# Transformer layer with two attention kinds and a product-key expert feed-forward

A Trainium2 kernel in Tile, and a series of changes to it. Each change is traced through the code, then its result is given.

The kernel takes four 128-token blocks through eight softmax heads and eight heads of a second kind, an output projection with layer norm, and a top-16 expert layer with a final norm. Blocks 0 and 1 fetch expert rows by indirect DMA from GpSimd into the pools `gat` and `g2`, and `gather_use` consumes them one at a time. Blocks 2 and 3 run densely over 128 chunks: TensorE multiplies `xf` with each `uT` chunk up to `LEAD` chunks ahead, ScalarE applies Gelu into `gl` tiles, VectorE multiplies in the gates, and `y_mm` accumulates split float32r products into four PSUM banks. Python generators interleave these streams, from block 3's softmax heads and block 1's second attention on inside `tc.manual_schedule()`. Semaphores follow from the tile accesses, and a tile whose tag has no free slot waits until an earlier tile of that tag has been read for the last time.

## The inputs

The reference program's inputs, by name, type and shape:

~~~text
x: float32 [1, 512, 1024]
w_in: float32 [1, 1024, 3072]
w_out: float32 [1, 1024, 1024]
ln1_g: float32 [1, 1024]
ln1_b: float32 [1, 1024]
peer_wq: float32 [1, 1024, 2048]
peer_sub_keys: float32 [1, 8, 2, 128, 128]
peer_u: float32 [1, 16384, 1024]
peer_v: float32 [1, 16384, 1024]
ln2_g: float32 [1, 1024]
ln2_b: float32 [1, 1024]
~~~

## The kernel

This version passes the check below. Parts that the changes do not touch are left out, as marked.

~~~python
from contextlib import ExitStack
from itertools import cycle
import numpy as np
import concourse.bass as bass
import concourse.tile as tile
from concourse import mybir
from concourse._compat import with_exitstack
F32 = mybir.dt.float32
F32R = mybir.dt.float32r
BF16 = mybir.dt.bfloat16
I32 = mybir.dt.int32
U32 = mybir.dt.uint32
AF = mybir.ActivationFunctionType
OP = mybir.AluOpType
AX = mybir.AxisListType
PSUM = bass.MemoryType.PSUM
P = 128
S = 512
D = 1024
KD = D // P
NT = S // P
HD = 64
NH = 8
PH = 8
TOPK = 16
NSEL = PH * TOPK
ALPHA = float(np.float32(2.0 ** 0.25))
EPS = 1e-5
NEG = -1.0e30
FMIN = -3.0e38
CUTS = [16, 8, 5, 4, 3, 2, 2, 2] + [1] * 8
OFFS = [sum(CUTS[:i]) for i in range(16)]
NCAND = sum(CUTS)
def make_consts():
# ... lines 35 to 54 left out
    small = np.concatenate([offs, doff, iota, np.arange(P, dtype=np.float32)])
    small = np.ascontiguousarray(np.broadcast_to(small[None, :], (P, 48 + P)).astype(np.float32))
    return {"c_cs": cs, "c_maska": mask_a, "c_maskb": mask_b, "c_tri": tri, "c_small": small,
            "c_ident": np.eye(P, dtype=np.float32)}
PARTS = (0,), (1, 2, 3)
SPAN = slice(0, P), slice(P, S)
ND = S - 2 * P
GRP = 16
NG32 = ND // GRP
CG = 8
TG = 4
LEAD = 30
KT = 6
MIXB = (5, 4, 2)
PRE0 = 64
QGATH = 3
QH = 2
PRE1 = 7
GSTEP = 24
GBUF = 3
GB1, GB2 = 5, 4
NG = 4 * P
GEND = P - 8
WBUF = 4
GST = 64
MAGIC = 12582912.0
PRE = 2 * P - 8
@with_exitstack
def build(ctx, nc, tc, a):
    def open_pool(stack, name, side, bufs=1, space=None):
        kw = {"space": space} if space is not None else {}
        return stack.enter_context(tc.tile_pool(name=name, bufs=bufs, side=side, **kw))
    const = open_pool(ctx, "const", "left")
    keep = open_pool(ctx, "keep", "left")
    ps_h = open_pool(ctx, "ps_h", "left", 2, PSUM)
    front = ctx.enter_context(ExitStack())
    ps_f = open_pool(front, "ps_f", "right", 1, PSUM)
    gat = open_pool(ctx, "gat", "right")
    rqs = ExitStack()
    rp = open_pool(rqs, "rp", "right")
    xsp = open_pool(rqs, "xsp", "right")
    wsp = open_pool(rqs, "wsp", "right")
    rq = open_pool(rqs, "rq", "right")
    wst = open_pool(ctx, "wst", "left", 2)
    qs = ExitStack()
    qkv = open_pool(qs, "qkv", "left")
    work = open_pool(qs, "work", "left", 2)
    qws = ExitStack()
    qw = open_pool(qws, "qw", "left")
    def high(pool, src, shape, nm, bufs=2):
        hi = pool.tile(shape, F32R, name=nm + "h", bufs=bufs)
        lo = pool.tile(shape, F32R, name=nm + "l", bufs=bufs)
        nc.scalar.activation(hi, src, AF.Copy)
        return hi, lo
    def low(src, parts):
        nc.vector.tensor_sub(parts[1], src, parts[0].bitcast(F32))
    def mm3(ps, ah, al, bh, bl, first, last, **kw):
        nc.tensor.matmul(ps, ah, bh, start=first, stop=False, **kw)
        nc.tensor.matmul(ps, ah, bl, start=False, stop=False, **kw)
        nc.tensor.matmul(ps, al, bh, start=False, stop=last, **kw)
    def wload(src, shape):
        w = wst.tile(shape, F32, name="w", bufs=WBUF)
        nc.sync.dma_start(w, src)
        parts = high(wsp, w, shape, "w")
        low(w, parts)
        return parts
    mm_banks = cycle(("m0", "m1", "m2"))
    def bank(nm):
        if nm == "mm":
            nm = next(mm_banks)
        return (ps_h if nm == "h" else ps_f).tile([P, 512], F32, name=nm, bufs=2 if nm == "h" else 1)
    def half_stats(r, st, i):
        nc.vector.bn_stats(st[:, i], r[:, i * 512:(i + 1) * 512])
    def stats_tile():
        return keep.tile([P, 2, 6], F32, name="st", bufs=4)
    def stats(st):
        s_ = stats_steps(st)
        next(s_)
        return next(s_)
    def stats_steps(st):
        mv = keep.tile([P, 2], F32, name="mv", bufs=2)
        nc.vector.bn_aggr(mv, st.rearrange("p a b -> p (a b)"))
        w = keep.tile([P, 4], F32, name="lw", bufs=2)
# ... lines 138 to 145 left out
        yield mv, w[:, 2:3]
    def transpose4(src, nm="tr"):
        tr = bank(nm).rearrange("p (j t) -> p j t", j=4)
        for j in range(4):
            nc.tensor.transpose(tr[:, j], src[:, j * P:(j + 1) * P], ident)
        return tr
    nc.scalar.preload_act_table_set("natural_log_exp_and_others")
    ones = const.tile([P, 1], F32, name="ones")
    nc.vector.memset(ones, 1.0)
    x2 = keep.tile([P, NT, D], F32, name="x2")
    gate0 = keep.tile([P, NSEL], F32, name="gate0")
    eidx = [[keep.tile([P, NSEL // 2], I32, name=f"eidx{t}{e}") for e in range(2)] for t in range(2)]
    hg = keep.tile([P, NSEL], F32, name="hg")
    gate1 = keep.tile([P, NSEL], F32, name="gate1")
    hg1 = keep.tile([P, NSEL], F32, name="hg1")
    gd = tc.dram_tile([P, P // CG - 1, NG32 - 1, CG, GRP], F32, name="gd")
    xh = xsp.tile([P, KD, S - P], F32R, name="x2h")
    xl = xsp.tile([P, KD, S - P], F32R, name="x2l")
    x0f = xsp.tile([P, KD, P], F32, name="x0f")
    o0f = xsp.tile([P, KD, P], F32, name="o0f")
    kA = qkv.tile([P, 4, S], F32, name="kA")
    kB = qkv.tile([P, 4, S], F32, name="kB")
    qA, qB = {}, {}
    v = qkv.tile([P, NT, D], F32, name="v")
    ident = const.tile([P, P], F32, name="c_ident")
    cs = qw.tile([P, NT, 32], F32, name="c_cs")
    small = const.tile([P, 48 + P], F32, name="c_small")
    iota = small[:, 48:]
    smallb = const.tile([P, 48], BF16, name="smallb")
    def xs(tb, k):
        sl = slice((tb - 1) * P, tb * P)
        return xh[:, k, sl], xl[:, k, sl]
    def split_x(k, t):
        nc.scalar.activation(xh[:, k], t, AF.Copy)
        nc.vector.tensor_sub(xl[:, k], t, xh[:, k].bitcast(F32))
    def rotary(q, tb):
        c_ = cs[:, tb, None, :]
        t1 = qw.tile([P, NH, 16], F32, name="t1")
        t2 = qw.tile([P, NH, 16], F32, name="t2")
        nc.vector.tensor_mul(t1, q[:, :, 0:16], c_[:, :, 0:16].to_broadcast([P, NH, 16]))
        nc.vector.tensor_mul(t2[:, :, 0:8], q[:, :, 8:16], c_[:, :, 16:24].to_broadcast([P, NH, 8]))
        nc.vector.tensor_mul(t2[:, :, 8:16], q[:, :, 0:8], c_[:, :, 24:32].to_broadcast([P, NH, 8]))
        nc.vector.tensor_add(q[:, :, 0:16], t1, t2)
    def turn(q, dst):
        tr = bank("tr").rearrange("p (j t) -> p j t", j=4)
        for j in range(4):
            nc.tensor.transpose(tr[:, j], q[:, 2 * j:2 * j + 2].rearrange("p h d -> p (h d)"), ident)
        nc.scalar.activation(dst, tr, AF.Copy)
    GROUPS = ("rot", kA, 1.0), ("tok", 0, 1.0), ("rot", qA, -0.125), ("t", kB, 1.0), ("tok", 512, 1.0), ("t", qB, 0.125)
    def target(g, pair):
        dst = GROUPS[g][1]
        if isinstance(dst, dict):
            dst[pair] = qkv.tile([P, 4, len(PARTS[pair]) * P], F32, name=f"q{'AB'[dst is qB]}{pair}")
            return dst[pair]
        return dst if isinstance(dst, int) else dst[:, :, SPAN[pair]]
    def place_tok(tb, kind, dst, scale, ps):
        if kind == "tok":
            nc.scalar.activation(v[:, tb, dst:dst + 512], ps, AF.Copy)
            return
        q = qw.tile([P, NH, HD], F32, name="q", bufs=2)
        nc.scalar.activation(q.rearrange("p h d -> p (h d)"), ps, AF.Copy, scale=scale)
        if kind == "rot":
            rotary(q, tb)
        turn(q, dst)
    def project_block0():
        for g, (kind, _, scale) in enumerate(GROUPS):
# ... lines 212 to 214 left out
            for i in range(4):
                ch, kq = (i // 2, i % 2) if kind == "t" else (0, i)
                w = wst.tile([P, kn, wd], F32, name="w", bufs=WBUF)
# ... lines 218 to 233 left out
    def project_in():
        tbs = PARTS[1]
        n = len(tbs)
        for g, (kind, _, scale) in enumerate(GROUPS):
# ... lines 238 to 240 left out
            for i in range(4):
                ch, kq = (i // 2, i % 2) if kind == "t" else (0, i)
                if g == 0:
                    for k in range(2):
                        t = qw.tile([P, 3 * P], F32, name="xt", bufs=2)
# ... lines 246 to 268 left out
    def group(tb):
        st = {"po": bank("h")}
        for n_ in ("nm", "z", "rz"):
            st[n_] = work.tile([P, NH], F32, name=n_, bufs=3)
        return st
    def head_a(tb, h, st, tag):
        n = (tb + 1) * P
        rows = slice((h % 2) * 64, (h % 2) * 64 + 64)
        ps = bank(tag)
        nc.tensor.matmul(ps[:, :n], qA[tb > 0][rows, h // 2, max(tb - 1, 0) * P:max(tb, 1) * P], kA[rows, h // 2, :n], start=True, stop=True)
        yield
        s_ = work.tile([P, 512], F32, name="su", bufs=5)
        nc.vector.tensor_tensor_reduce(s_[:, :n], ps[:, :n], maska[:, (3 - tb) * P:], 1.0, 3.0e38,
                                       op0=OP.add, op1=OP.min, accum_out=st["nm"][:, h:h + 1])
        yield
        nc.scalar.activation(s_[:, :n], s_[:, :n], AF.Exp, bias=st["nm"][:, h:h + 1], scale=-1.0, accum_out=st["z"][:, h:h + 1])
        yield
        tr = ps.rearrange("p (b t) -> p b t", b=4)
        for kb in range(tb + 1):
            nc.tensor.transpose(tr[:, kb], s_[:, kb * P:(kb + 1) * P], ident)
        yield
        pT = s_.rearrange("p (b t) -> p b t", b=4)
        if tb == 3:
            nc.vector.tensor_copy(pT, tr)
        else:
            nc.scalar.activation(pT[:, :tb + 1], tr[:, :tb + 1], AF.Copy)
        yield
        for kb in range(tb + 1):
            nc.tensor.matmul(st["po"][:, h * HD:(h + 1) * HD], pT[:, kb], v[:, kb, h * HD:(h + 1) * HD], start=kb == 0, stop=kb == tb)
        yield
    def head_b(tb, h, st, tag):
        n = (tb + 1) * P
        rows = slice((h % 2) * 64, (h % 2) * 64 + 64)
        ps = bank(tag).rearrange("p (b t) -> p b t", b=4)
        for kb in range(tb + 1):
            nc.tensor.matmul(ps[:, kb], kB[rows, h // 2, kb * P:(kb + 1) * P], qB[tb > 0][rows, h // 2, max(tb - 1, 0) * P:max(tb, 1) * P],
                             start=kb == 0, stop=False, skip_group_check=True)
        nc.tensor.matmul(ps[:, tb], identb, maskb, start=False, stop=True, skip_group_check=True)
        yield
        zf = ps.rearrange("p b t -> p (b t)")[:, :n]
        u = work.tile([P, 512], F32, name="su", bufs=5)
        nc.scalar.activation(u[:, :n], zf, AF.Abs)
        nc.scalar.activation(u[:, :n], u[:, :n], AF.Exp, scale=-1.0)
        nc.scalar.activation(u[:, :n], u[:, :n], AF.Ln, bias=ones)
        yield
        nc.vector.scalar_tensor_tensor(u[:, :n], zf, 0.0, u[:, :n], op0=OP.max, op1=OP.add)
        yield
        nc.tensor.matmul(zf, tri, u[:, :n], start=False, stop=tb == 0, skip_group_check=True)
        for j in range(1, tb + 1):
            nc.tensor.matmul(zf[:, :n - j * P], mones, u[:, j * P:n], start=False, stop=j == tb, skip_group_check=True)
        yield
        nc.scalar.activation(u[:, :n], zf, AF.Exp)
        yield
        at = u.rearrange("p (b t) -> p b t", b=4)
        for kb in range(tb + 1):
            nc.tensor.matmul(st["po"][:, h * HD:(h + 1) * HD], at[:, kb], v[:, kb, 512 + h * HD:512 + (h + 1) * HD], start=kb == 0, stop=kb == tb)
        yield
    def close_a(st):
        o = work.tile([P, 512], F32, name="o", bufs=3)
        nc.vector.reciprocal(st["rz"], st["z"])
        nc.vector.tensor_mul(o.rearrange("p (h d) -> p h d", h=NH), st["po"].rearrange("p (h d) -> p h d", h=NH), st["rz"][:, :, None].to_broadcast([P, NH, HD]))
        return o
    def close_b(st):
        o = work.tile([P, 512], F32, name="o", bufs=3)
        nc.scalar.activation(o, st["po"], AF.Copy)
        return o
    def heads(tb, done, one, close, k0):
        st = group(tb)
        for h in range(NH):
            for _ in one(tb, h, st, next(tags)):
                pass
            yield
        done.append((close(st), tb, k0))
    def heads_a(tb, done):
        return heads(tb, done, head_a, close_a, 0)
    def heads_b(tb, done):
        return heads(tb, done, head_b, close_b, 4)
    def xcol(tb, ks):
        return x1[:, ks] if tb == 1 else xf[:, ks, (tb - 2) * P:(tb - 1) * P]
    def place(done):
        for o, tb, k0 in done:
            tr = transpose4(o)
            if tb:
                nc.scalar.activation(xcol(tb, slice(k0, k0 + 4)), tr, AF.Copy)
                continue
            nc.scalar.activation(o0f[:, k0:k0 + 4], tr, AF.Copy)
        done.clear()
    def epilogue(kind, tb, st):
        o = (close_a if kind == "a" else close_b)(st)
        yield
        place([(o, tb, 0 if kind == "a" else 4)])
        yield
    def attend_a(tb):
        done = []
        yield from heads_a(tb, done)
        place(done)
    def attend_b(tb):
        done = []
        yield from heads_b(tb, done)
        place(done)
    def x0(ks):
        return x0f[:, ks]
    def until(main, side, ratio):
        n = 0
        for _ in main:
            n += 1
            while n >= ratio:
                n -= ratio
                next(side, None)
    def chain(*steps):
        for s_ in steps:
            yield from s_
    def run(*steps):
        ratio = steps[-1] if isinstance(steps[-1], tuple) else (1,) * len(steps)
        for _ in mix(*steps[:len(ratio)], ratio):
            pass
    def mix(*steps):
        ratio = steps[-1]
        live = [(s_, r) for s_, r in zip(steps, ratio)]
        while live:
            for s_, r in list(live):
                for _ in range(r):
                    if next(s_, s_) is s_:
                        live.remove((s_, r))
                        break
                    yield
    def head(steps, n):
        for _ in range(n):
            if next(steps, steps) is steps:
                return
            yield
    sts = {}
    top, topi = {}, {}
    def add_out(tb, c, ps):
        sl = slice(c * 512, (c + 1) * 512)
        nc.vector.scalar_tensor_tensor(x2[:, tb, sl], x2[:, tb, sl], ALPHA, ps, op0=OP.mult, op1=OP.add)
        if c == 0:
            sts[tb] = stats_tile()
        half_stats(x2[:, tb], sts[tb], c)
    def wraw(src, shape):
        w = wst.tile(shape, F32, name="w", bufs=WBUF)
        nc.sync.dma_start(w, src)
        return w
    def project_first():
        for c in range(2):
            ps = bank("h")
            for kq in range(4):
                w = wraw(a["w_out"][c, kq], [P, 2, 512])
                for k in range(2):
                    kk = 2 * kq + k
                    nc.tensor.matmul(ps, o0f[:, kk], w[:, k], start=kk == 0, stop=kk == KD - 1)
                yield
            add_out(0, c, ps)
    wo, ln1 = {}, []
    def load_out():
        for c in range(2):
            for kq in range(4):
                wo[c, kq] = wop.tile([P, 2, 512], F32, name=f"wo{c}{kq}")
                nc.scalar.dma_start(wo[c, kq], a["w_out"][c, kq])
                yield
        for n in ("ln1_g", "ln1_b"):
            ln1.append(wop.tile([P, D], F32, name=n))
            nc.scalar.dma_start(ln1[-1], a[n].to_broadcast([P, D]))
            yield
    def project_out(tb):
        for c in range(2):
            ps = bank(("m2", "tr")[c])
            for kq in range(4):
                for k in range(2):
                    kk = 2 * kq + k
                    nc.tensor.matmul(ps, xcol(tb, kk), wo[c, kq][:, k], start=kk == 0, stop=kk == KD - 1)
                yield
            if c == 0:
                yield
            add_out(tb, c, ps)
    def normalize(tb):
        t = [] if tb == 0 else ln1
        if tb == 0:
            for n in ("ln1_g", "ln1_b"):
                t.append(wst.tile([P, D], F32, name="w", bufs=WBUF))
                nc.sync.dma_start(t[-1], a[n].to_broadcast([P, D]))
        r = x2[:, tb]
        s_ = stats_steps(sts[tb])
        mv = next(s_)
        halves = [slice(g * 512, (g + 1) * 512) for g in range(2)]
        for sl in halves:
            nc.vector.scalar_tensor_tensor(r[:, sl], r[:, sl], mv[:, 0:1], t[0][:, sl], op0=OP.subtract, op1=OP.mult)
        if tb:
            yield
        mv, rs = next(s_)
        for sl in halves:
            nc.vector.scalar_tensor_tensor(r[:, sl], r[:, sl], rs, t[1][:, sl], op0=OP.mult, op1=OP.add)
        yield
        for g in range(2):
            tr = transpose4(r[:, g * 512:(g + 1) * 512], "a" if g and tb == 0 else "tr")
            ks = slice(4 * g, 4 * g + 4)
            if tb:
                nc.scalar.activation(xcol(tb, ks), tr, AF.Copy)
            else:
                nc.scalar.activation(x0(ks), tr, AF.Copy)
        yield
    def topk16(tb, i, sc):
        for _ in topk_ops(tb, i, sc):
            pass
    def topk_ops(tb, i, sc):
        s2 = rq.tile([P, P], F32, name="s2", bufs=3)
        nc.vector.max(top[tb][:, i, 0:8], sc)
        yield
        nc.vector.max_index(topi[tb][:, i, 0:8], top[tb][:, i, 0:8], sc)
        yield
        nc.vector.match_replace(s2, top[tb][:, i, 0:8], sc, FMIN)
        yield
        nc.vector.max(top[tb][:, i, 8:16], s2)
        yield
        nc.vector.max_index(topi[tb][:, i, 8:16], top[tb][:, i, 8:16], s2)
        yield
    def keys(c):
        skT = rq.tile([P, 2, P], F32, name="skT", bufs=2)
        nc.sync.dma_start(skT, a["skT"][:, 2 * c:2 * c + 2])
        return skT
    def tops(tbs):
        for tb in tbs:
            p = r1 if tb == 1 else rp
            top[tb] = p.tile([P, 16, 16], F32, name=f"top{tb}")
            topi[tb] = p.tile([P, 16, 16], U32, name=f"topi{tb}")
    def query_first():
        tops((0,))
        ws = [wraw(a["peer_wq"][:, 0, kh], [P, 4, 256]) for kh in range(2)]
        for c in range(8):
            skT = keys(c)
            sc = rq.tile([P, 3, P], F32, name="sc", bufs=2)
            for j in range(2):
# ... lines 501 to 504 left out
                qT = rq.tile([P, 3 * P], F32, name="qT", bufs=2)[:, :P]
# ... lines 506 to 513 left out
            yield
    wqt, skt, qps, qts, scs = {}, {}, {}, {}, {}
    def load_q(c):
        if c < 8:
            for kh in range(2):
                wqt[c, kh] = wq.tile([P, 4, 256], F32, name="wq", bufs=4)
                nc.sync.dma_start(wqt[c, kh], a["peer_wq"][:, c, kh])
            skt[c] = keys(c)
    def q_mm(it, tbs):
        c, j = it // 2, it % 2
        if it not in qps:
            qps[it] = bank("ab"[j])[:, :3 * P]
        fresh = 1 in tbs
        for kk in range(KD):
            w = wqt[c, kk // 4][:, kk % 4, j * P:(j + 1) * P]
            if fresh:
                nc.tensor.matmul(qps[it][:, :P], w, x1[:, kk], start=kk == 0, stop=kk == KD - 1, skip_group_check=True)
            lo, hi = max(tbs[0], 2), tbs[-1] + 1
            nc.tensor.matmul(qps[it][:, (lo - 1) * P:(hi - 1) * P], w, xf[:, kk, (lo - 2) * P:(hi - 2) * P], start=False, stop=kk == KD - 1, skip_group_check=True)
    def q_copy(it):
        qts[it] = rq.tile([P, 3 * P], F32, name="qT", bufs=2)
        nc.scalar.activation(qts[it], qps.pop(it), AF.Copy)
    def q_scores(it):
        qT, skT = qts.pop(it), skt[it // 2]
        psc = bank(("m0", "m1")[it % 2])[:, :3 * P]
        for t in range(3):
            sl = slice(t * P, (t + 1) * P)
            nc.tensor.matmul(psc[:, sl], qT[:, sl], skT[:, it % 2], start=True, stop=True)
        scs[it] = rq.tile([P, 3, P], F32, name="sc", bufs=3)
        nc.scalar.activation(scs[it].rearrange("p t n -> p (t n)"), psc, AF.Copy)
    def route_steps(tb, h0=0, n=PH):
        hs = slice(h0, h0 + n)
        ks = slice(h0 * 16, (h0 + n) * 16)
        NK = n * 16
        def rt(shape, nm, dt=F32):
            return rq.tile(shape, dt, name=nm, bufs=1)
# ... lines 550 to 562 left out
        def best_ops(h):
            c2 = rq.tile([P, NCAND], F32, name="c2", bufs=2)
# ... lines 565 to 596 left out
        HS = H2 * 16
        big = [P, H2, 16, 16]
        for e in range(n // H2):
# ... lines 600 to 603 left out
            ge = (rq if tb else wst).tile([P, HS, 16], F32, name="w", bufs=1 if tb else WBUF)
# ... lines 605 to 638 left out
        s1 = rp.tile([P, P], BF16, name="s1", bufs=2)
        sg = rp.tile([P, 2, P], F32, name="sg", bufs=2)
        nc.scalar.activation(s1, tr[:, 0], AF.Copy)
        nc.scalar.activation(sg, tr[:, 1:3], AF.Copy)
        gate[tb] = s1, sg
        yield
    def load_x2():
        for tb in range(NT):
            nc.sync.dma_start(x2[:, tb], a["x"][tb * P:(tb + 1) * P])
            yield
    gus = {}
    yg = []
    g2 = []
    sets = (gate0, hg), (gate1, hg1)
    def gather(n):
        tb, kind, j = n // (2 * P), n // P % 2, n % P
        u = gat.tile([P, D], F32, name="g", bufs=GB1) if not g2 or n % (GB1 + GB2) < GB1 else g2[0].tile([P, D], F32, name="g2", bufs=GB2)
        nc.gpsimd.indirect_dma_start(out=u, out_offset=None, in_=a["peer_v" if kind else "peer_u"],
                                     in_offset=bass.IndirectOffsetOnAxis(ap=eidx[tb][j // 64][:, j % 64:j % 64 + 1], axis=0))
        return u
    def gather_use(n, u):
# ... lines 660 to 672 left out
        else:
            acc = (x, yg[0])[j % 2]
            nc.vector.scalar_tensor_tensor(acc, u, hs[:, j:j + 1], acc, op0=OP.mult, op1=OP.add)
        if kind and j == P - 1:
            nc.vector.tensor_add(x, x, yg[0])
    done = issued = 0
    limit = 0
    def gathers(n):
        nonlocal done, issued
        while done < n:
            ahead_ = GB1 + GB2 if g2 else GB1
            while issued < min(done + ahead_ - 1, limit):
                gus[issued] = gather(issued)
                issued += 1
            gather_use(done, gus.pop(done))
            done += 1
            yield
    pb = project_block0()
    run(head(pb, 12))
    def wcl(name, shape):
        t = work.tile(shape, F32, name=name, bufs=1)
        nc.gpsimd.dma_start(t, a[name])
        return t
    maska = wcl("c_maska", [P, NT * P])
    tri = wcl("c_tri", [P, P])
    maskbf = work.tile([P, 512], F32, name="su", bufs=5)[:, :P]
    nc.gpsimd.dma_start(maskbf, a["c_maskb"])
    identb = work.tile([P, P], BF16, name="identb", bufs=1)
    nc.vector.tensor_copy(identb, ident)
    nc.vector.tensor_copy(smallb, small[:, :48])
    maskb = work.tile([P, P], BF16, name="maskb", bufs=1)
    nc.vector.tensor_copy(maskb, maskbf)
    mones = work.tile([P, P], F32, name="mones", bufs=1)
# ... lines 706 to 708 left out
    NS = len(steps)
    hot1, hot, hot2, gps, stages = {}, {}, {}, {}, {}
    def one_hot_b(s):
        if s < NS:
            tb, t = steps[s]
            hot1[s] = gb.tile([P, P, TG], BF16, name="o1b", bufs=GBUF)
            nc.vector.tensor_tensor(hot1[s], gate[tb][0][:, None, t:t + TG].to_broadcast([P, P, TG]), iob, op=OP.is_equal)
    def one_hot_2(s):
        if s < NS:
            tb, t = steps[s]
            hot2[s] = gb.tile([P, TG, P], F32, name="o2")
            nc.vector.tensor_tensor(hot2[s], gate[tb][1][:, 0, t:t + TG, None].to_broadcast([P, TG, P]),
                                    iota[:, None, :].to_broadcast([P, TG, P]), op=OP.is_equal)
    def gated(s):
        if s < NS:
            tb, t = steps[s]
            o1b = hot1.pop(s)
            hot[s] = gb.tile([P, TG, P], F32, name="o1", bufs=GBUF)
            for j in range(TG):
                nc.scalar.activation(hot[s][:, j], o1b[:, :, j], AF.Copy, scale=gate[tb][1][:, 1, t + j:t + j + 1])
    def g_mm(s):
        o1, o2 = hot.pop(s), hot2.pop(s)
        gps[s] = bank(("a", "b", "mm", "mm", "mm")[s % 5])
        for j in range(TG):
            nc.tensor.matmul(gps[s][:, j * P:(j + 1) * P], o2[:, j], o1[:, j], start=True, stop=True)
    def g_out(s):
        gi, t0 = s * TG // GRP, s * TG % GRP
        if t0 == 0:
            stages[0] = stg.tile([P, P, GRP], F32, name="stage") if gi < NG32 - 1 else glast
        nc.scalar.activation(stages[0][:, :, t0:t0 + TG], gps.pop(s).rearrange("p (j i) -> p i j", j=TG), AF.Copy)
        if t0 + TG == GRP and gi < NG32 - 1:
            for i, e in ((CG, GST), (GST, P)):
                nc.sync.dma_start(gd[:, i // CG - 1:e // CG - 1, gi], stages[0][:, i:e].rearrange("p (g c) t -> p g c t", c=CG))
            nc.scalar.activation(gts[0][:, gi], stages[0][:, :CG], AF.Copy)
    def load_u(c):
        if c < P:
            us[c] = wst.tile([P, KD, P], F32, name="w", bufs=WBUF)
            nc.sync.dma_start(us[c], a["uT"][c])
    def gelu(c, ps):
        if c % 2 == 0:
            gls[c // 2] = up.tile([P, 2, ND], F32, name="gl", bufs=LEAD // 2 + 2)
        nc.scalar.activation(gls[c // 2][:, c % 2], ps[:, :ND], AF.Gelu)
    hps = {}
    def h_part(c, k0, k1):
        if k0 == 0:
            hps[c] = ps_h.tile([P, 512], F32, name="h", bufs=2)
        for k in range(k0, k1):
            nc.tensor.matmul(hps[c][:, :ND], us[c][:, k], xf[:, k], start=k == 0, stop=k == KD - 1)
        if k1 == KD:
            del us[c]
    def h_mm(c):
        if c < P:
            h_part(c, 0, KD)
            gelu(c, hps.pop(c))
    ahead = iter([(c, k) for c in range(LEAD) for k in range(KD)])
    def run_ahead(n):
        out = None
        for _ in range(n):
            nxt_ = next(ahead, None)
            if nxt_ is None:
                break
            c, k = nxt_
            if c == k == 0:
                for i in range(3):
                    load_u(i)
            if k == 0:
                load_u(c + 3)
                if c and c - 1 in hps:
                    out = c - 1
            h_part(c, k, k + 1)
        if out is not None:
            gelu(out, hps.pop(out))
    tags = cycle("ab")
    proj = project_in()
    run(pb, attend_a(0), load_x2(), (3, 2, 1))
    tags = cycle(("a", "b", "mm", "mm", "mm"))
    run(attend_b(0))
    run(project_first())
    tags = cycle("ab")
    norm = normalize(0)
    next(norm)
    run(head(proj, 3))
    run(norm)
    first = query_first()
    run(head(first, 4))
    run(first, route_steps(0, 0, 4), (1, 6))
    rest = []
    limit = PRE0 + GB1 - 1
    early = gathers(PRE0)
    until(mix(route_steps(0, 4, 4), head(early, PRE1), (2, 1)), proj, 1)
    run(head(early, 12), head(proj, 8), (3, 2))
    run(early, proj, chain(heads_a(1, rest), heads_a(2, rest)), MIXB)
    qws.close()
    rqs.close()
    xf = open_pool(ctx, "xfp", "right").tile([P, KD, 2 * P], F32, name="xf")
    g2.append(open_pool(ctx, "g2", "right"))
    yg.append(g2[0].tile([P, D], F32, name="yg"))
    r1 = open_pool(ctx, "r1", "right")
    rp = open_pool(rqs, "rp", "right")
    wqs = ExitStack()
    x1 = open_pool(wqs, "x1p", "right").tile([P, KD, P], F32, name="x1")
    wos = ExitStack()
    wop = open_pool(wos, "wop", "right")
    limit = 2 * P
    gs = gathers(NG)
    place(rest)
    def load_g(c):
        if c < P and c % CG == 0:
            gts[c // CG] = gtp.tile([P, NG32 - 1, CG, GRP], F32, name="gt")
            if c:
                nc.sync.dma_start(gts[c // CG], gd[:, c // CG - 1])
    def load_v(c):
        if c >= P:
            return
        vs[c] = vq.tile([P, D], F32, name="v", bufs=3)
        nc.sync.dma_start(vs[c], a["peer_v"][c * P:(c + 1) * P])
    with tc.manual_schedule():
        def take(n):
            for _ in head(gs, n):
                pass
        tasks = [(kind, tb, h) for kind, tb, h in
                 [("a", 3, 0), ("a", 3, 1)] + [x_ for g_ in range(4) for x_ in (("b", 1, 2 * g_), ("b", 1, 2 * g_ + 1), ("a", 3, g_ + 2))]
                 + [("a", 3, 6), ("a", 3, 7)] + [("b", tb, h) for tb in (2, 3) for h in range(NH)]]
        NTASK = len(tasks)
        live, sts_, after = {}, {}, []
        fill = iter(())
        lo_ = load_out()
        for i in range(-1, NTASK + 2):
            def go(j):
                if 0 <= j < NTASK:
                    next(live[j])
            next(lo_, None)
            new = i + 1 < NTASK
            if new:
                kind, tb, h = tasks[i + 1]
                if h == 0:
                    sts_[kind, tb] = group(tb)
                live[i + 1] = (head_a if kind == "a" else head_b)(tb, h, sts_[kind, tb], ("a", "b", "m0", "m1")[(i + 1) % 4])
                go(i + 1)
            go(i)
            for g_ in list(after):
                if next(g_, g_) is g_:
                    after.remove(g_)
            if new:
                go(i + 1)
            next(fill, None)
            go(i - 1)
            go(i - 1)
            take(3 if i >= 24 else 2 if i >= 14 else i % 4 > 0)
            next(fill, None)
            if i >= 2:
                go(i - 2)
                kind, tb, h = tasks[i - 2]
                if h == NH - 1:
                    after.append(epilogue(kind, tb, sts_[kind, tb]))
            if (fill_at := {16: 1, 28: 2}.get(i)):
                fill = chain(fill, project_out(fill_at), normalize(fill_at))
        for g_ in after:
            for _ in g_:
                take(2)
        for _ in fill:
            pass
        qs.close()
        up = open_pool(ctx, "up", "left")
        qls = ExitStack()
        wq = open_pool(qls, "wq", "left")
        rq = open_pool(qls, "rq", "left")
        tops(PARTS[1])
        load_q(0)
        for _ in project_out(3):
            take(1)
        norm = normalize(3)
        next(norm)
        take(1)
        next(norm)
        q_mm(0, (1, 2))
        q_mm(1, (1, 2))
        take(1)
        run(norm)
        wos.close()
        for it in range(18):
            if it < 16:
                if it % 2 == 0:
                    load_q(it // 2 + 1)
                q_mm(it, (3,) if it < 2 else (1, 2, 3))
                q_copy(it)
            if 1 <= it <= 16:
                q_scores(it - 1)
            if it >= 2:
                ops = [topk_ops(tb, it - 2, scs[it - 2][:, t]) for t, tb in enumerate(PARTS[1])]
                for r in range(5):
                    for o_ in ops:
                        next(o_)
                    if r < QGATH:
                        take(1)
            else:
                take(2)
            run_ahead(QH)
        qls.close()
        wqs.close()
        glast = open_pool(ctx, "gls", "left").tile([P, P, GRP], F32, name="glast")
        gtp = open_pool(ctx, "gtp", "left", 2)
        stg = open_pool(ctx, "stg", "left", 2)
        rq = open_pool(rqs, "rq", "right")
        gb = open_pool(rqs, "gb", "right", 2)
        iob = gb.tile([P, P, TG], BF16, name="iob", bufs=1)
        nc.vector.tensor_copy(iob, iota[:, :, None].to_broadcast([P, P, TG]))
        load_g(0)
        for i, _ in enumerate(route_steps(2)):
            if i < 9:
                run_ahead(KD)
            if i % 3 == 1:
                take(1)
        run_ahead(KD)
        run_ahead(KD)
        take(3)
        one_hot_b(0)
        one_hot_b(1)
        gated(0)
        one_hot_2(0)
        third, late = route_steps(3), route_steps(1)
        vq = open_pool(ctx, "vq", "left", 2)
        for n in range(3):
            load_v(n)
        for s in range(NS):
            one_hot_b(s + 2)
            gated(s + 1)
            one_hot_2(s + 1)
            if next(third, third) is third:
                if s % 2 == 0 or next(late, late) is late:
                    run(head(gs, 1))
            g_mm(s)
            if s:
                g_out(s - 1)
            run_ahead(1 + (s % 2 == 0))
        run(late)
        limit = NG
        g_out(NS - 1)
        rqs.close()
        vp = open_pool(ctx, "vp", "left", 2)
        def split_v(c, part=3):
            if c < P:
                if part & 1:
                    k = c % 3 if c >= P - 9 else 0
                    if k:
                        pool, nm, n = ((gat, "g", GB1), (g2[0], "g2", GB2))[k - 1]
                        vsp[c] = [pool.tile([P, D], F32R, name=nm, bufs=n) for _ in range(2)]
                    else:
                        vsp[c] = [vp.tile([P, D], F32R, name="v" + s_, bufs=3) for s_ in "hl"]
                    nc.scalar.activation(vsp[c][0], vs[c], AF.Copy)
                if part & 2:
                    low(vs.pop(c), vsp[c])
        for c, k in ahead:
            if k == 0:
                load_u(c + 3)
            h_part(c, k, KD)
            if c - 1 in hps:
                gelu(c - 1, hps.pop(c - 1))
            for _ in range(KD - 1 - k):
                next(ahead)
            for _ in head(gs, 3):
                pass
        gelu(LEAD - 1, hps.pop(LEAD - 1))
        split_v(0)
        front.close()
        ps_y = open_pool(ctx, "ps_y", "right", 1, PSUM)
        yps = [[ps_y.tile([P, 512], F32, name=f"y{t}{h}") for h in range(2)] for t in range(2)]
        def act_prep(c, n, part=3):
            if part & 1:
                gl = gls[c // 2][:, c % 2:c % 2 + n]
                g4 = gl.rearrange("p n (a b) -> p n a b", b=GRP)
                nc.vector.tensor_mul(g4[:, :, :-1], g4[:, :, :-1], gts[c // CG][:, :, c % CG:c % CG + n].rearrange("p a n b -> p n a b"))
                nc.vector.tensor_mul(gl[:, :, ND - GRP:], gl[:, :, ND - GRP:], glast[:, c:c + n])
                if c >= P - 12:
                    ah, al = (up.tile([P, 2, ND], F32R, name="gl", bufs=LEAD // 2 + 2) for _ in range(2))
                else:
                    hl = vp.tile([P, 2, 2 * ND], F32R, name="a", bufs=2)
                    ah, al = hl[:, :, :ND], hl[:, :, ND:]
                nc.scalar.activation(ah, gl, AF.Copy)
                for i in range(n):
                    acts[c + i] = ah[:, i], al[:, i]
                pre_a[c] = ah, al, gl
            if part & 2:
                ah, al, gl = pre_a.pop(c)
                nc.vector.tensor_sub(al, gl, ah.bitcast(F32))
        def y_mm(t, c, halves=(0, 1)):
            ah, al = (x_[:, t * P:(t + 1) * P] for x_ in acts[c])
            vh, vl = vsp[c]
            terms = (ah, vh), (ah, vl), (al, vh)
            for n, (s_, w_) in enumerate(terms):
                for hf in halves:
                    nc.tensor.matmul(yps[t][hf], s_, w_[:, hf * 512:(hf + 1) * 512],
                                     start=c == 0 and n == 0, stop=c == P - 1 and n == len(terms) - 1)
        def final(tb):
            sls = [slice(hf * 512, (hf + 1) * 512) for hf in range(2)]
            st = stats_tile()
            if tb < 2:
                y = x2[:, tb]
                for hf in range(2):
                    half_stats(y, st, hf)
                yield
            else:
                y = wst.tile([P, D], F32, name="w", bufs=WBUF)
                for hf, sl in enumerate(sls):
                    nc.vector.scalar_tensor_tensor(y[:, sl], x2[:, tb, sl], ALPHA, yps[tb - 2][hf], op0=OP.mult, op1=OP.add)
                    half_stats(y, st, hf)
                    yield
            mv, rs = stats(st)
            yield
            for sl in sls:
                nc.vector.scalar_tensor_tensor(y[:, sl], y[:, sl], mv[:, 0:1], ln2[0][:, sl], op0=OP.subtract, op1=OP.mult)
                nc.vector.scalar_tensor_tensor(y[:, sl], y[:, sl], rs, ln2[1][:, sl], op0=OP.mult, op1=OP.add)
                (nc.gpsimd if tb < 2 else nc.sync).dma_start(a["out"][tb * P:(tb + 1) * P, sl], y[:, sl])
                yield
        pre_a = {}
        act_prep(0, 2)
        todo2 = iter(())
        def spent(b, e):
            return 0.16 * (e - b) + 0.84 * max(0, min(e, P - LEAD) - b)
        pre = done
        nxt = {"v": 1, "a": 2, "l": 3}
        def upto(kind, last, use):
            now = list(range(nxt[kind], min(last, P - 1) + 1))
            nxt[kind] += len(now)
            for c in now:
                use(c)
            return now
        def upto_a(last):
            now = []
            while nxt["a"] <= min(last, P - 1):
                c = nxt["a"]
                n = 2
                nxt["a"] += n
                act_prep(c, n, 1)
                now.append((c, n))
            return now
        def split_all(c):
            ext = max(0, c - (P - 11))
            nv = upto("v", min(c + 5, c + 1 + (c > P - LEAD) + ext), lambda k: split_v(k, 1))
            na = upto_a(c + 1 + max(0, ext - 1))
            for k in nv:
                split_v(k, 2)
            for k in na:
                act_prep(*k, 2)
        for c in range(P - KT):
            split_all(c)
            goal = min(NG, pre - (-(NG - pre) * spent(0, c) // spent(0, GEND)))
            if done < goal:
                for _ in gathers(int(goal)):
                    pass
                if done == NG:
                    todo2 = chain(todo2, final(1))
            next(todo2, None)
            h_mm(c + LEAD)
            for t in range(2):
                y_mm(t, c)
            load_u(c + LEAD + 3)
            load_g(c + 4)
            upto("l", nxt["v"] + 2, load_v)
            if c == P - LEAD:
                nc.scalar.preload_act_table_set("natural_log_exp_and_others")
                todo2 = final(0)
                ln2 = []
                for n in ("ln2_g", "ln2_b"):
                    ln2.append(wst.tile([P, D], F32, name="w", bufs=WBUF))
                    nc.sync.dma_start(ln2[-1], a[n].to_broadcast([P, D]))
        upto("l", P, load_v)
        for c in range(P - KT, P):
            split_all(c)
        run(todo2)
        for t in range(2):
            for hfs in ((0, 1),) if t == 0 else ((0,), (1,)):
                for c in range(P - KT, P):
                    y_mm(t, c, hfs)
            run(final(t + 2))
def by_tile(w, g):
    if g in (3, 4):
        return w.reshape(2, 4, P, 2, 256).transpose(3, 0, 2, 1, 4).reshape(4, P, 1024)
    return w.reshape(4, 2, P, 512).transpose(0, 2, 1, 3).reshape(4, P, 1024)
# ... lines 1088 to 1105 left out
def kernel(**inputs):
    import concourse.bacc as bacc
    from concourse.bass_utils import run_bass_kernel_spmd
    nc = bacc.Bacc("TRN2", target_bir_lowering=False, num_devices=1)
    arrays = layout(inputs)
    aps = {n: nc.dram_tensor(n, v.shape, mybir.dt.from_np(v.dtype), kind="ExternalInput").ap() for n, v in arrays.items()}
    aps["out"] = nc.dram_tensor("out", (S, D), F32, kind="ExternalOutput").ap()
    with tile.TileContext(nc) as tc:
        build(nc, tc, aps)
    r = run_bass_kernel_spmd(nc, [arrays], core_ids=[0])
    return r.results[0]["out"].reshape(1, S, D)
~~~

## The check

Each version is built for the chip and then run in the instruction-level simulator with its race detector on. The run must end, and the outputs must be finite and agree with the reference within bounds. A version can fail by a data race (a PSUM bank conflict among them), a semaphore race, a deadlock, NaN or inf, wrong values, a read of memory that it has not written, or a refusal by the build. The simulator fills memory that was never written with NaN and refuses most reads of bytes that still belong to an earlier tile. Tile gives a tile its slot at its first write; tiles of one tag take their slots in the order in which the code first writes them, while other ready work may be reordered; a deadlock over slots is found when the kernel is built.

## Change 1, to the kernel above

This one passes the check and is taken as given; a later change starts from it.

~~~diff
--- before.py
+++ after.py
@@ -72,7 +72,7 @@
 PRE1 = 7
 GSTEP = 24
 GBUF = 3
-GB1, GB2 = 5, 4
+GB1, GB2, GB3 = 5, 4, 2
 NG = 4 * P
 GEND = P - 8
 WBUF = 4
@@ -95,6 +95,7 @@
     xsp = open_pool(rqs, "xsp", "right")
     wsp = open_pool(rqs, "wsp", "right")
     rq = open_pool(rqs, "rq", "right")
+    g3 = open_pool(rqs, "g3", "right")
     wst = open_pool(ctx, "wst", "left", 2)
     qs = ExitStack()
     qkv = open_pool(qs, "qkv", "left")
~~~

## Change 2, to the kernel above

~~~diff
--- before.py
+++ after.py
@@ -63,7 +63,9 @@
 NG32 = ND // GRP
 CG = 8
 TG = 4
-LEAD = 30
+LEAD = 48
+GLA, GLB = 21, 5
+EVERY = 4
 KT = 6
 MIXB = (5, 4, 2)
 PRE0 = 64
@@ -746,7 +748,8 @@
             nc.sync.dma_start(us[c], a["uT"][c])
     def gelu(c, ps):
         if c % 2 == 0:
-            gls[c // 2] = up.tile([P, 2, ND], F32, name="gl", bufs=LEAD // 2 + 2)
+            late_ = c // 2 % (GLA + GLB) >= GLA
+            gls[c // 2] = (up2 if late_ else up).tile([P, 2, ND], F32, name="gl", bufs=GLB if late_ else GLA)
         nc.scalar.activation(gls[c // 2][:, c % 2], ps[:, :ND], AF.Gelu)
     hps = {}
     def h_part(c, k0, k1):
@@ -812,9 +815,10 @@
     limit = 2 * P
     gs = gathers(NG)
     place(rest)
+    gtp = []
     def load_g(c):
         if c < P and c % CG == 0:
-            gts[c // CG] = gtp.tile([P, NG32 - 1, CG, GRP], F32, name="gt")
+            gts[c // CG] = gtp[c // CG % 2].tile([P, NG32 - 1, CG, GRP], F32, name="gt")
             if c:
                 nc.sync.dma_start(gts[c // CG], gd[:, c // CG - 1])
     def load_v(c):
@@ -906,16 +910,18 @@
             run_ahead(QH)
         qls.close()
         wqs.close()
+        up2 = open_pool(ctx, "up2", "left")
         glast = open_pool(ctx, "gls", "left").tile([P, P, GRP], F32, name="glast")
-        gtp = open_pool(ctx, "gtp", "left", 2)
-        stg = open_pool(ctx, "stg", "left", 2)
+        gtp.append(open_pool(ctx, "gt0", "left"))
+        sgs = ExitStack()
+        stg = open_pool(sgs, "stg", "left", 2)
         rq = open_pool(rqs, "rq", "right")
         gb = open_pool(rqs, "gb", "right", 2)
         iob = gb.tile([P, P, TG], BF16, name="iob", bufs=1)
         nc.vector.tensor_copy(iob, iota[:, :, None].to_broadcast([P, P, TG]))
         load_g(0)
         for i, _ in enumerate(route_steps(2)):
-            if i < 9:
+            if i < 13:
                 run_ahead(KD)
             if i % 3 == 1:
                 take(1)
@@ -927,9 +933,6 @@
         gated(0)
         one_hot_2(0)
         third, late = route_steps(3), route_steps(1)
-        vq = open_pool(ctx, "vq", "left", 2)
-        for n in range(3):
-            load_v(n)
         for s in range(NS):
             one_hot_b(s + 2)
             gated(s + 1)
@@ -940,14 +943,21 @@
             g_mm(s)
             if s:
                 g_out(s - 1)
-            run_ahead(1 + (s % 2 == 0))
+            run_ahead(2)
         run(late)
         limit = NG
         g_out(NS - 1)
         rqs.close()
+        sgs.close()
+        gtp.append(open_pool(ctx, "gt1", "left"))
+        vq = open_pool(ctx, "vq", "left", 2)
+        for n in range(3):
+            load_v(n)
         vp = open_pool(ctx, "vp", "left", 2)
+        def plain(c):
+            return P - LEAD <= c < P - KT and c // 2 % EVERY == 0
         def split_v(c, part=3):
-            if c < P:
+            if c < P and not plain(c):
                 if part & 1:
                     k = c % 3 if c >= P - 9 else 0
                     if k:
@@ -979,8 +989,12 @@
                 g4 = gl.rearrange("p n (a b) -> p n a b", b=GRP)
                 nc.vector.tensor_mul(g4[:, :, :-1], g4[:, :, :-1], gts[c // CG][:, :, c % CG:c % CG + n].rearrange("p a n b -> p n a b"))
                 nc.vector.tensor_mul(gl[:, :, ND - GRP:], gl[:, :, ND - GRP:], glast[:, c:c + n])
+                if plain(c):
+                    for i in range(n):
+                        acts[c + i] = gl[:, i],
+                    return
                 if c >= P - 12:
-                    ah, al = (up.tile([P, 2, ND], F32R, name="gl", bufs=LEAD // 2 + 2) for _ in range(2))
+                    ah, al = (up.tile([P, 2, ND], F32R, name="gl", bufs=GLA) for _ in range(2))
                 else:
                     hl = vp.tile([P, 2, 2 * ND], F32R, name="a", bufs=2)
                     ah, al = hl[:, :, :ND], hl[:, :, ND:]
@@ -988,13 +1002,16 @@
                 for i in range(n):
                     acts[c + i] = ah[:, i], al[:, i]
                 pre_a[c] = ah, al, gl
-            if part & 2:
+            if part & 2 and c in pre_a:
                 ah, al, gl = pre_a.pop(c)
                 nc.vector.tensor_sub(al, gl, ah.bitcast(F32))
         def y_mm(t, c, halves=(0, 1)):
-            ah, al = (x_[:, t * P:(t + 1) * P] for x_ in acts[c])
-            vh, vl = vsp[c]
-            terms = (ah, vh), (ah, vl), (al, vh)
+            if plain(c):
+                terms = (acts[c][0][:, t * P:(t + 1) * P], vs[c]),
+            else:
+                ah, al = (x_[:, t * P:(t + 1) * P] for x_ in acts[c])
+                vh, vl = vsp[c]
+                terms = (ah, vh), (ah, vl), (al, vh)
             for n, (s_, w_) in enumerate(terms):
                 for hf in halves:
                     nc.tensor.matmul(yps[t][hf], s_, w_[:, hf * 512:(hf + 1) * 512],
@@ -1024,7 +1041,7 @@
         act_prep(0, 2)
         todo2 = iter(())
         def spent(b, e):
-            return 0.16 * (e - b) + 0.84 * max(0, min(e, P - LEAD) - b)
+            return 0.4 * (e - b) + 0.6 * max(0, min(e, P - LEAD) - b)
         pre = done
         nxt = {"v": 1, "a": 2, "l": 3}
         def upto(kind, last, use):
~~~

The change raises `LEAD` to 48, splits the `gl` tiles over `up` and `up2`, moves several left-side pools, and gives some late chunks one float32 product instead of three split ones. Two things are to be checked: whether every `gl` slot is rewritten only after its last reader, and whether each `load_v` takes a `v` slot whose readers, `y_mm` of plain chunks included, come earlier in the code.

`gl` has 21 + 5 = 26 slots. At even `c`, `h_mm(c + LEAD)` starts pair `c // 2 + 24` in the slot of pair `c // 2 - 2`, last read by the `tensor_sub` in `act_prep` of chunk `c - 4`, earlier in the code, as no chunk below 80 is plain; that holds. `load_v(k)` reuses the slot of an earlier chunk. A plain chunk's `y_mm` comes later in the code but needs nothing of chunk `k`, so that DMA merely waits.

`spent(0, 116)` is 94.4 and `spent(0, GEND)` is 96, so floor((`NG` - `pre`) / 60) gathers are unread after `c` = 116. `pre` is at most 256 + 3 * 25, since `run_ahead` leaves at most 25 chunks, so three or more remain. Gathers 509 to 511, with `n % 9` of 5 to 7, hold three of four `g2` slots.

At `c` = 117 `split_v(119)` picks `g2`, as 119 % 3 is 2. The high part takes the fourth slot and `low` needs another. The Trainium skill's PSUM page calls Vector's queue strict FIFO, and `gather_use(509)` stands behind `low`. The high part is freed only by `y_mm(t, 119)`, which reads the low part. The circle is closed.

Verdict: it deadlocks.

Result: the version deadlocked.

~~~text
DeadlockException: Deadlock detected!
Tile g2_11525 (needed by I-11532, InstTensorTensor from kernel.py::112) is waiting for a slot of tag 'g2' (without tag= or offset=, a tile's tag is its name) of pool 'g2' (bufs=4); all of that tag's slots are held by g2_11405, g2_11428, g2_11448, g2_11524.
Tile v_11547 (needed by I-11548, InstDMACopy from kernel.py::828) is waiting for a slot of tag 'v' (without tag= or offset=, a tile's tag is its name) of pool 'vq' (bufs=3); all of that tag's slots are held by v_11476, v_11501, v_11522.
If the tiles on a line above must be live at the same time, raise bufs= for their tag or give some of them another tag.
  line 1130, in kernel: with tile.TileContext(nc) as tc:
~~~

## Change 3, on top of change 1

~~~diff
--- before.py
+++ after.py
@@ -289,10 +289,7 @@
             nc.tensor.transpose(tr[:, kb], s_[:, kb * P:(kb + 1) * P], ident)
         yield
         pT = s_.rearrange("p (b t) -> p b t", b=4)
-        if tb == 3:
-            nc.vector.tensor_copy(pT, tr)
-        else:
-            nc.scalar.activation(pT[:, :tb + 1], tr[:, :tb + 1], AF.Copy)
+        nc.scalar.activation(pT[:, :tb + 1], tr[:, :tb + 1], AF.Copy)
         yield
         for kb in range(tb + 1):
             nc.tensor.matmul(st["po"][:, h * HD:(h + 1) * HD], pT[:, kb], v[:, kb, h * HD:(h + 1) * HD], start=kb == 0, stop=kb == tb)
@@ -522,15 +519,16 @@
             skt[c] = keys(c)
     def q_mm(it, tbs):
         c, j = it // 2, it % 2
-        if it not in qps:
+        fresh = it not in qps
+        if fresh:
             qps[it] = bank("ab"[j])[:, :3 * P]
-        fresh = 1 in tbs
         for kk in range(KD):
             w = wqt[c, kk // 4][:, kk % 4, j * P:(j + 1) * P]
-            if fresh:
-                nc.tensor.matmul(qps[it][:, :P], w, x1[:, kk], start=kk == 0, stop=kk == KD - 1, skip_group_check=True)
-            lo, hi = max(tbs[0], 2), tbs[-1] + 1
-            nc.tensor.matmul(qps[it][:, (lo - 1) * P:(hi - 1) * P], w, xf[:, kk, (lo - 2) * P:(hi - 2) * P], start=False, stop=kk == KD - 1, skip_group_check=True)
+            rows = [(slice(P, 3 * P), xf[:, kk])] if 2 in tbs else []
+            if 1 in tbs:
+                rows.append((slice(0, P), x1[:, kk]))
+            for n, (sl, x_) in enumerate(rows):
+                nc.tensor.matmul(qps[it][:, sl], w, x_, start=fresh and kk == n == 0, stop=kk == KD - 1, skip_group_check=True)
     def q_copy(it):
         qts[it] = rq.tile([P, 3 * P], F32, name="qT", bufs=2)
         nc.scalar.activation(qts[it], qps.pop(it), AF.Copy)
@@ -681,7 +679,7 @@
     def gathers(n):
         nonlocal done, issued
         while done < n:
-            ahead_ = GB1 + GB2 if g2 else GB1
+            ahead_ = GB1 + (GB2 if g2 else GB3 if issued < PRE0 else 0)
             while issued < min(done + ahead_ - 1, limit):
                 gus[issued] = gather(issued)
                 issued += 1
@@ -769,9 +767,6 @@
             if nxt_ is None:
                 break
             c, k = nxt_
-            if c == k == 0:
-                for i in range(3):
-                    load_u(i)
             if k == 0:
                 load_u(c + 3)
                 if c and c - 1 in hps:
@@ -798,7 +793,7 @@
     early = gathers(PRE0)
     until(mix(route_steps(0, 4, 4), head(early, PRE1), (2, 1)), proj, 1)
     run(head(early, 12), head(proj, 8), (3, 2))
-    run(early, proj, chain(heads_a(1, rest), heads_a(2, rest)), MIXB)
+    run(early, proj, chain(*(heads_a(tb, rest) for tb in PARTS[1])), MIXB)
     qws.close()
     rqs.close()
     xf = open_pool(ctx, "xfp", "right").tile([P, KD, 2 * P], F32, name="xf")
@@ -827,9 +822,7 @@
         def take(n):
             for _ in head(gs, n):
                 pass
-        tasks = [(kind, tb, h) for kind, tb, h in
-                 [("a", 3, 0), ("a", 3, 1)] + [x_ for g_ in range(4) for x_ in (("b", 1, 2 * g_), ("b", 1, 2 * g_ + 1), ("a", 3, g_ + 2))]
-                 + [("a", 3, 6), ("a", 3, 7)] + [("b", tb, h) for tb in (2, 3) for h in range(NH)]]
+        tasks = [("b", tb, h) for tb in (3, 2, 1) for h in range(NH)]
         NTASK = len(tasks)
         live, sts_, after = {}, {}, []
         fill = iter(())
@@ -843,8 +836,8 @@
             if new:
                 kind, tb, h = tasks[i + 1]
                 if h == 0:
-                    sts_[kind, tb] = group(tb)
-                live[i + 1] = (head_a if kind == "a" else head_b)(tb, h, sts_[kind, tb], ("a", "b", "m0", "m1")[(i + 1) % 4])
+                    sts_[tb] = group(tb)
+                live[i + 1] = head_b(tb, h, sts_[tb], ("a", "b", "m0", "m1")[(i + 1) % 4])
                 go(i + 1)
             go(i)
             for g_ in list(after):
@@ -855,15 +848,18 @@
             next(fill, None)
             go(i - 1)
             go(i - 1)
-            take(3 if i >= 24 else 2 if i >= 14 else i % 4 > 0)
+            take(3 if 10 <= i < 18 else 2)
             next(fill, None)
             if i >= 2:
                 go(i - 2)
                 kind, tb, h = tasks[i - 2]
                 if h == NH - 1:
-                    after.append(epilogue(kind, tb, sts_[kind, tb]))
-            if (fill_at := {16: 1, 28: 2}.get(i)):
+                    after.append(epilogue(kind, tb, sts_[tb]))
+            if (fill_at := {NH + 3: 3, 2 * NH + 3: 2}.get(i)):
                 fill = chain(fill, project_out(fill_at), normalize(fill_at))
+            if i == 2 * NH:
+                for c in range(3):
+                    load_u(c)
         for g_ in after:
             for _ in g_:
                 take(2)
@@ -876,14 +872,15 @@
         rq = open_pool(qls, "rq", "left")
         tops(PARTS[1])
         load_q(0)
-        for _ in project_out(3):
+        for _ in project_out(1):
             take(1)
-        norm = normalize(3)
+        norm = normalize(1)
         next(norm)
+        q_mm(0, (2, 3))
         take(1)
         next(norm)
-        q_mm(0, (1, 2))
-        q_mm(1, (1, 2))
+        q_mm(1, (2, 3))
+        run_ahead(4)
         take(1)
         run(norm)
         wos.close()
@@ -891,7 +888,7 @@
             if it < 16:
                 if it % 2 == 0:
                     load_q(it // 2 + 1)
-                q_mm(it, (3,) if it < 2 else (1, 2, 3))
+                q_mm(it, (1,) if it < 2 else (1, 2, 3))
                 q_copy(it)
             if 1 <= it <= 16:
                 q_scores(it - 1)
~~~

The change moves block 3's `heads_a` ahead of the manual schedule, reverses the order of blocks in the tasks, reworks `q_mm`, and lengthens the early gather lookahead by `GB3`. Two things are to be checked: whether early gathers running further ahead in `gat` still obtain their slots without a deadlock, and whether `q_mm` accumulates every block once, from normalized columns, under its new `start` flags.

`ahead_` is 5 + 2 = 7 while `issued < PRE0`, so `gather(done + 5)` precedes `gather_use(done)`: six tiles for five `g` slots. This stands before `tc.manual_schedule()`. Gather `n` waits for `gather_use(n - 5)`, which reads a tile first written earlier under the same tag and nothing of gather `n`, so it can be scheduled first and no circle forms. From `issued` = 64 `ahead_` is 5 again, and at most five tiles are live.

Block 3's tasks 0 to 7 are placed at `i` = 11, and `NH + 3` = 11 then chains `project_out(3)`; block 2 is placed and chained at 19. `for _ in fill` finishes both before `q_mm(0, (2, 3))`, so `xf` is normalized. `run(norm)` writes `x1` before `q_mm(it, (1,))`. Iterations 2 to 15 take all three blocks in one call.

The single `start`, on `xf` at `kk` = 0, clears the written bits of the whole bank in all four quadrants, as the Trainium skill's PSUM page states. The first `x1` product overwrites columns 0 to 127 and later ones add.

Verdict: it passes the check.

Result: the version passed the check.

## Change 4, to the kernel above

~~~diff
--- before.py
+++ after.py
@@ -797,7 +797,7 @@
     early = gathers(PRE0)
     until(mix(route_steps(0, 4, 4), head(early, PRE1), (2, 1)), proj, 1)
     run(head(early, 12), head(proj, 8), (3, 2))
-    run(early, proj, chain(heads_a(1, rest), heads_a(2, rest)), MIXB)
+    run(early, proj, chain(*(heads_a(tb, rest) for tb in PARTS[1])), MIXB)
     qws.close()
     rqs.close()
     xf = open_pool(ctx, "xfp", "right").tile([P, KD, 2 * P], F32, name="xf")
@@ -826,9 +826,7 @@
         def take(n):
             for _ in head(gs, n):
                 pass
-        tasks = [(kind, tb, h) for kind, tb, h in
-                 [("a", 3, 0), ("a", 3, 1)] + [x_ for g_ in range(4) for x_ in (("b", 1, 2 * g_), ("b", 1, 2 * g_ + 1), ("a", 3, g_ + 2))]
-                 + [("a", 3, 6), ("a", 3, 7)] + [("b", tb, h) for tb in (2, 3) for h in range(NH)]]
+        tasks = [("b", tb, h) for tb in (3, 2, 1) for h in range(NH)]
         NTASK = len(tasks)
         live, sts_, after = {}, {}, []
         fill = iter(())
~~~

The change computes `heads_a` for blocks 1, 2 and 3 before the manual schedule and reduces `tasks` to `head_b` for blocks 3, 2 and 1. Two things are to be checked: whether the three `o` tiles kept in `rest` hold their slots until `place(rest)` reads them, and whether `fill_at` starts `project_out` and `normalize` for each block it serves after that block's `epilogue` has placed its columns.

Each `heads_a` generator appends one `close_a` tile to `rest`, so blocks 1, 2 and 3 fill the three slots of `o` with `bufs=3`. Block 0's two `o` tiles were read by `place` in `attend_a(0)` and `attend_b(0)`, and the next `o` is taken by an `epilogue` that follows `place(rest)`. The first place holds, and columns 0 to 3 of every block are written.

Tasks 16 to 23 are now block 1's `head_b`. Its `epilogue` is appended at `i` = 25, the last iteration, when task `i - 2` = 23 ends, and `for g_ in after` behind the loop closes it and writes `x1[:, 4:8]` for the first time. But `{16: 1, 28: 2}` chains `project_out(1)` at the end of `i` = 16.

The two `next(fill, None)` calls of `i` = 17 multiply `kk` 0 to 3. The first of `i` = 18 reaches `kk` = 4 and reads `x1[:, 4]`, well before its write. `x1p` lies on the right side that `rqs.close()` released, `wsp` included, so the matmul reads bytes of an earlier tile. Block 2's entry, 28, is never reached, since `i` ends at 25, so block 2 is not projected at all.

Verdict: it reads memory that it has not written, or goes out of bounds.

Result: the version read memory that it had not written, or went out of bounds.

~~~text
RuntimeError: Attempt to read data for sbuf tensor x1_2527 (id: 414) accessed memory that's potentially conflicting with
  - wl_2224 (line 106, id: 381)
~~~

## Change 5, to the kernel above

~~~diff
--- before.py
+++ after.py
@@ -63,7 +63,10 @@
 NG32 = ND // GRP
 CG = 8
 TG = 4
-LEAD = 30
+LEAD = 46
+GLA, GLB = 21, 4
+VBUF = 4
+EVERY = 4
 KT = 6
 MIXB = (5, 4, 2)
 PRE0 = 64
@@ -746,7 +749,8 @@
             nc.sync.dma_start(us[c], a["uT"][c])
     def gelu(c, ps):
         if c % 2 == 0:
-            gls[c // 2] = up.tile([P, 2, ND], F32, name="gl", bufs=LEAD // 2 + 2)
+            late_ = c // 2 % (GLA + GLB) >= GLA
+            gls[c // 2] = (up2 if late_ else up).tile([P, 2, ND], F32, name="gl", bufs=GLB if late_ else GLA)
         nc.scalar.activation(gls[c // 2][:, c % 2], ps[:, :ND], AF.Gelu)
     hps = {}
     def h_part(c, k0, k1):
@@ -812,15 +816,16 @@
     limit = 2 * P
     gs = gathers(NG)
     place(rest)
+    gtp = []
     def load_g(c):
         if c < P and c % CG == 0:
-            gts[c // CG] = gtp.tile([P, NG32 - 1, CG, GRP], F32, name="gt")
+            gts[c // CG] = gtp[c // CG % 2].tile([P, NG32 - 1, CG, GRP], F32, name="gt")
             if c:
                 nc.sync.dma_start(gts[c // CG], gd[:, c // CG - 1])
     def load_v(c):
         if c >= P:
             return
-        vs[c] = vq.tile([P, D], F32, name="v", bufs=3)
+        vs[c] = vq.tile([P, D], F32, name="v", bufs=VBUF)
         nc.sync.dma_start(vs[c], a["peer_v"][c * P:(c + 1) * P])
     with tc.manual_schedule():
         def take(n):
@@ -906,16 +911,18 @@
             run_ahead(QH)
         qls.close()
         wqs.close()
+        up2 = open_pool(ctx, "up2", "left")
         glast = open_pool(ctx, "gls", "left").tile([P, P, GRP], F32, name="glast")
-        gtp = open_pool(ctx, "gtp", "left", 2)
-        stg = open_pool(ctx, "stg", "left", 2)
+        gtp.append(open_pool(ctx, "gt0", "left"))
+        sgs = ExitStack()
+        stg = open_pool(sgs, "stg", "left", 2)
         rq = open_pool(rqs, "rq", "right")
         gb = open_pool(rqs, "gb", "right", 2)
         iob = gb.tile([P, P, TG], BF16, name="iob", bufs=1)
         nc.vector.tensor_copy(iob, iota[:, :, None].to_broadcast([P, P, TG]))
         load_g(0)
         for i, _ in enumerate(route_steps(2)):
-            if i < 9:
+            if i < 13:
                 run_ahead(KD)
             if i % 3 == 1:
                 take(1)
@@ -927,9 +934,6 @@
         gated(0)
         one_hot_2(0)
         third, late = route_steps(3), route_steps(1)
-        vq = open_pool(ctx, "vq", "left", 2)
-        for n in range(3):
-            load_v(n)
         for s in range(NS):
             one_hot_b(s + 2)
             gated(s + 1)
@@ -940,14 +944,21 @@
             g_mm(s)
             if s:
                 g_out(s - 1)
-            run_ahead(1 + (s % 2 == 0))
+            run_ahead(2)
         run(late)
         limit = NG
         g_out(NS - 1)
         rqs.close()
+        sgs.close()
+        gtp.append(open_pool(ctx, "gt1", "left"))
+        vq = open_pool(ctx, "vq", "left", 2)
+        for n in range(3):
+            load_v(n)
         vp = open_pool(ctx, "vp", "left", 2)
+        def plain(c):
+            return P - LEAD <= c < P - KT and c // 2 % EVERY == 0
         def split_v(c, part=3):
-            if c < P:
+            if c < P and not plain(c):
                 if part & 1:
                     k = c % 3 if c >= P - 9 else 0
                     if k:
@@ -979,8 +990,12 @@
                 g4 = gl.rearrange("p n (a b) -> p n a b", b=GRP)
                 nc.vector.tensor_mul(g4[:, :, :-1], g4[:, :, :-1], gts[c // CG][:, :, c % CG:c % CG + n].rearrange("p a n b -> p n a b"))
                 nc.vector.tensor_mul(gl[:, :, ND - GRP:], gl[:, :, ND - GRP:], glast[:, c:c + n])
+                if plain(c):
+                    for i in range(n):
+                        acts[c + i] = gl[:, i],
+                    return
                 if c >= P - 12:
-                    ah, al = (up.tile([P, 2, ND], F32R, name="gl", bufs=LEAD // 2 + 2) for _ in range(2))
+                    ah, al = (up.tile([P, 2, ND], F32R, name="gl", bufs=GLA) for _ in range(2))
                 else:
                     hl = vp.tile([P, 2, 2 * ND], F32R, name="a", bufs=2)
                     ah, al = hl[:, :, :ND], hl[:, :, ND:]
@@ -988,13 +1003,16 @@
                 for i in range(n):
                     acts[c + i] = ah[:, i], al[:, i]
                 pre_a[c] = ah, al, gl
-            if part & 2:
+            if part & 2 and c in pre_a:
                 ah, al, gl = pre_a.pop(c)
                 nc.vector.tensor_sub(al, gl, ah.bitcast(F32))
         def y_mm(t, c, halves=(0, 1)):
-            ah, al = (x_[:, t * P:(t + 1) * P] for x_ in acts[c])
-            vh, vl = vsp[c]
-            terms = (ah, vh), (ah, vl), (al, vh)
+            if plain(c):
+                terms = (acts[c][0][:, t * P:(t + 1) * P], vs[c]),
+            else:
+                ah, al = (x_[:, t * P:(t + 1) * P] for x_ in acts[c])
+                vh, vl = vsp[c]
+                terms = (ah, vh), (ah, vl), (al, vh)
             for n, (s_, w_) in enumerate(terms):
                 for hf in halves:
                     nc.tensor.matmul(yps[t][hf], s_, w_[:, hf * 512:(hf + 1) * 512],
@@ -1024,11 +1042,15 @@
         act_prep(0, 2)
         todo2 = iter(())
         def spent(b, e):
-            return 0.16 * (e - b) + 0.84 * max(0, min(e, P - LEAD) - b)
+            return 0.4 * (e - b) + 0.6 * max(0, min(e, P - LEAD) - b)
         pre = done
         nxt = {"v": 1, "a": 2, "l": 3}
-        def upto(kind, last, use):
-            now = list(range(nxt[kind], min(last, P - 1) + 1))
+        def upto(kind, last, use, at=P):
+            now = []
+            for c in range(nxt[kind], min(last, P - 1) + 1):
+                if kind == "l" and plain(c - VBUF) and c - VBUF > at:
+                    break
+                now.append(c)
             nxt[kind] += len(now)
             for c in now:
                 use(c)
@@ -1044,7 +1066,7 @@
             return now
         def split_all(c):
             ext = max(0, c - (P - 11))
-            nv = upto("v", min(c + 5, c + 1 + (c > P - LEAD) + ext), lambda k: split_v(k, 1))
+            nv = upto("v", min(c + 5, c + 1 + (c > P - LEAD) + ext, nxt["l"] - 1), lambda k: split_v(k, 1))
             na = upto_a(c + 1 + max(0, ext - 1))
             for k in nv:
                 split_v(k, 2)
@@ -1064,7 +1086,7 @@
                 y_mm(t, c)
             load_u(c + LEAD + 3)
             load_g(c + 4)
-            upto("l", nxt["v"] + 2, load_v)
+            upto("l", nxt["v"] + 2, load_v, c)
             if c == P - LEAD:
                 nc.scalar.preload_act_table_set("natural_log_exp_and_others")
                 todo2 = final(0)
~~~

The change raises `LEAD` to 46, splits `gl` over `up` and `up2`, uses single float32 products for some late chunks, and holds `v` in `VBUF` slots with a guard in `upto`. Two things are to be checked: whether the guard orders each `load_v` after the `y_mm` reads of its slot while `vsp` stays ready, and whether `gl` slots are rewritten only after their last readers.

`upto` runs after `y_mm(t, c)` with `at` = `c`, and stops before `load_v(k)` while chunk `k - 4` is plain and beyond `c`, so that chunk's `y_mm` comes first. `split_v` stops at `nxt["l"] - 1`; at `c` = 120 chunk 123 is already split. `gl` has 21 + 4 = 25 slots: pair `c // 2 + 23` takes that of pair `c // 2 - 2`, last read by the `tensor_sub` in `act_prep` of chunk `c - 4`, earlier in the code, as no chunk below 82 is plain. Both places hold.

`spent(0, 116)` is 95.6 and `spent(0, GEND)` is 97.2. `run_ahead` leaves at most 23 chunks, so `pre` is at most 256 + 3 * 23 = 325, and floor(187 * 1.6 / 97.2) = 3 gathers or more are unread after `c` = 116. Gathers 509, 510 and 511 hold three of four `g2` slots.

At `c` = 117 `split_v(119)` picks `g2`, as 119 % 3 is 2. Its high part takes the fourth slot; `low` waits for another, ahead of `gather_use(509)` on Vector. `y_mm(t, 119)` cannot free the high part without the low one. `load_v(123)` then waits behind chunks 119 to 122. The circle is closed.

Verdict: it deadlocks.

Result: the version deadlocked.

~~~text
DeadlockException: Deadlock detected!
Tile v_11589 (needed by I-11590, InstDMACopy from kernel.py::829) is waiting for a slot of tag 'v' (without tag= or offset=, a tile's tag is its name) of pool 'vq' (bufs=4); all of that tag's slots are held by v_11503, v_11528, v_11549, v_11574.
Tile g2_11552 (needed by I-11559, InstTensorTensor from kernel.py::113) is waiting for a slot of tag 'g2' (without tag= or offset=, a tile's tag is its name) of pool 'g2' (bufs=4); all of that tag's slots are held by g2_11432, g2_11453, g2_11473, g2_11551.
If the tiles on a line above must be live at the same time, raise bufs= for their tag or give some of them another tag.
  line 1135, in kernel: with tile.TileContext(nc) as tc:
~~~
